# Window-attention phase: new unit order, SBUF pool placement and K/V load timing, with finer pacing of the gate and projection filler through both attention phases

A Trainium2 kernel in Tile, reviewed for correctness before it was run.

## The reference

~~~python
import jax, jax.numpy as jnp
from jax import lax
import numpy as np
D_MODEL = 1024
BATCH = 1
SEQ = 2048
DEPTH = 1
GRID_W = 64
HEAD_DIM = 64
A_HEADS = D_MODEL // (2 * HEAD_DIM)
A_KV_HEADS = A_HEADS // 4
A_WINDOW = 128
A_BLOCK = 128
B_HEADS = D_MODEL // (2 * HEAD_DIM)
B_KH_MAX = 8
B_KW = 16
D_FF = 4 * D_MODEL
EPS = 1e-6
A_WIDTH = A_HEADS * HEAD_DIM
A_KV_WIDTH = A_KV_HEADS * HEAD_DIM
B_WIDTH = B_HEADS * HEAD_DIM
IN_WIDTH = A_WIDTH + 2 * A_KV_WIDTH + 3 * B_WIDTH + 2 * D_MODEL
kernel_name = "hybrid_window_gqa_natten_gated_encoder"
def rms_norm(x, g):
    xf = x.astype(jnp.float32)
    var = jnp.mean(xf * xf, axis=-1, keepdims=True)
    return (xf * lax.rsqrt(var + EPS)).astype(x.dtype) * g
def alibi_slopes(n):
    return 2.0 ** (-8.0 * jnp.arange(1, n + 1, dtype=jnp.float32) / n)
def windowed_gqa(q, k, v, sink):
    b, s, _, d = q.shape
    nb = s // A_BLOCK
    grp = A_HEADS // A_KV_HEADS
    qb = q.reshape(b, nb, A_BLOCK, A_KV_HEADS, grp, d)
    pad = ((0, 0), (A_BLOCK, A_BLOCK), (0, 0), (0, 0))
    kp = jnp.pad(k, pad)
    vp = jnp.pad(v, pad)
    slopes = alibi_slopes(A_HEADS).reshape(A_KV_HEADS, grp)
    sink_f = sink.astype(jnp.float32).reshape(A_KV_HEADS, grp)
    scale = d ** -0.5
    def block(i):
        qi = qb[:, i]
        ki = lax.dynamic_slice_in_dim(kp, i * A_BLOCK, 3 * A_BLOCK, axis=1)
        vi = lax.dynamic_slice_in_dim(vp, i * A_BLOCK, 3 * A_BLOCK, axis=1)
        q_pos = i * A_BLOCK + jnp.arange(A_BLOCK)
        k_pos = (i - 1) * A_BLOCK + jnp.arange(3 * A_BLOCK)
        dist = jnp.abs(q_pos[:, None] - k_pos[None, :])
        valid = (dist <= A_WINDOW) & (k_pos[None, :] >= 0) & (k_pos[None, :] < s)
        sc = jnp.einsum('bqkgd,bskd->bkgqs', qi, ki).astype(jnp.float32) * scale
        sc = sc - slopes[:, :, None, None] * dist.astype(jnp.float32)
        sc = jnp.where(valid, sc, -jnp.inf)
        sink_col = jnp.broadcast_to(sink_f[None, :, :, None, None], sc.shape[:-1] + (1,))
        p = jax.nn.softmax(jnp.concatenate([sc, sink_col], axis=-1), axis=-1)[..., :-1]
        return jnp.einsum('bkgqs,bskd->bqkgd', p.astype(v.dtype), vi)
    out = lax.map(block, jnp.arange(nb))
    return jnp.moveaxis(out, 0, 1).reshape(b, s, A_WIDTH)
def neighborhood_attn(q, k, v, rpb):
    b, s, h, d = q.shape
    rows = s // GRID_W
    kh = min(B_KH_MAX, rows)
    qg = q.reshape(b, rows, GRID_W, h, d)
    kg = k.reshape(b, rows, GRID_W, h, d)
    vg = v.reshape(b, rows, GRID_W, h, d)
    cols = jnp.arange(GRID_W)
    col_start = jnp.clip(cols - B_KW // 2, 0, GRID_W - B_KW)
    col_idx = col_start[:, None] + jnp.arange(B_KW)[None, :]
    dc = col_idx - cols[:, None] + (B_KW - 1)
    rpb_f = rpb.astype(jnp.float32)
    scale = d ** -0.5
    def row(r):
        r0 = jnp.clip(r - kh // 2, 0, rows - kh)
        kr = lax.dynamic_slice_in_dim(kg, r0, kh, axis=1)
        vr = lax.dynamic_slice_in_dim(vg, r0, kh, axis=1)
        kn = kr[:, :, col_idx]
        vn = vr[:, :, col_idx]
        qr = lax.dynamic_index_in_dim(qg, r, axis=1, keepdims=False)
        sc = jnp.einsum('bchd,brckhd->bhcrk', qr, kn).astype(jnp.float32) * scale
        dr = r0 + jnp.arange(kh) - r + (B_KH_MAX - 1)
        bias = rpb_f[:, dr[:, None, None], dc[None, :, :]]
        sc = sc + jnp.transpose(bias, (0, 2, 1, 3))[None]
        p = jax.nn.softmax(sc.reshape(b, h, GRID_W, kh * B_KW), axis=-1)
        p = p.reshape(b, h, GRID_W, kh, B_KW).astype(v.dtype)
        return jnp.einsum('bhcrk,brckhd->bchd', p, vn)
    out = lax.map(row, jnp.arange(rows))
    return jnp.moveaxis(out, 0, 1).reshape(b, s, B_WIDTH)
def setup_inputs(seed: int = 0) -> dict:
    key = jax.random.key(seed)
    ks = jax.random.split(key, 14)
    f32 = jnp.float32
    def nrm(k, shape, scale):
        return jax.random.normal(k, shape, f32) * scale
    return {
        "x": nrm(ks[0], (BATCH, SEQ, D_MODEL), 1.0),
        "norm_mix": 1.0 + nrm(ks[1], (DEPTH, D_MODEL), 0.02),
        "w_in": nrm(ks[2], (DEPTH, D_MODEL, IN_WIDTH), D_MODEL ** -0.5),
        "b_gate": nrm(ks[3], (DEPTH, 2 * D_MODEL), 0.01),
        "sink": nrm(ks[4], (DEPTH, A_HEADS), 0.5),
        "rpb": nrm(ks[5], (DEPTH, B_HEADS, 2 * B_KH_MAX - 1, 2 * B_KW - 1), 0.1),
        "w_proj_a": nrm(ks[6], (DEPTH, A_WIDTH, D_MODEL), A_WIDTH ** -0.5),
        "w_proj_b": nrm(ks[7], (DEPTH, B_WIDTH, D_MODEL), B_WIDTH ** -0.5),
        "w_out": nrm(ks[8], (DEPTH, D_MODEL, D_MODEL), D_MODEL ** -0.5),
        "norm_mlp": 1.0 + nrm(ks[9], (DEPTH, D_MODEL), 0.02),
        "w_up": nrm(ks[10], (DEPTH, D_MODEL, D_FF), D_MODEL ** -0.5),
        "w_down": nrm(ks[11], (DEPTH, D_FF, D_MODEL), D_FF ** -0.5),
        "norm_final": 1.0 + nrm(ks[12], (D_MODEL,), 0.02),
    }
def reference(x, norm_mix, w_in, b_gate, sink, rpb, w_proj_a, w_proj_b, w_out,
              norm_mlp, w_up, w_down, norm_final):
    b, s, _ = x.shape
    sizes = [A_WIDTH, A_KV_WIDTH, A_KV_WIDTH, B_WIDTH, B_WIDTH, B_WIDTH, D_MODEL, D_MODEL]
    offsets = [int(o) for o in np.cumsum(sizes)[:-1]]
    for l in range(DEPTH):
        h = rms_norm(x, norm_mix[l])
        z = h @ w_in[l]
        q_a, k_a, v_a, q_b, k_b, v_b, g_a, g_b = jnp.split(z, offsets, axis=-1)
        y_a = windowed_gqa(q_a.reshape(b, s, A_HEADS, HEAD_DIM),
                           k_a.reshape(b, s, A_KV_HEADS, HEAD_DIM),
                           v_a.reshape(b, s, A_KV_HEADS, HEAD_DIM), sink[l])
        y_b = neighborhood_attn(q_b.reshape(b, s, B_HEADS, HEAD_DIM),
                                k_b.reshape(b, s, B_HEADS, HEAD_DIM),
                                v_b.reshape(b, s, B_HEADS, HEAD_DIM), rpb[l])
        gates = jax.nn.sigmoid((jnp.concatenate([g_a, g_b], axis=-1) + b_gate[l])
                               .astype(jnp.float32)).astype(x.dtype)
        merged = (gates[..., :D_MODEL] * (y_a @ w_proj_a[l])
                  + gates[..., D_MODEL:] * (y_b @ w_proj_b[l]))
        x = x + merged @ w_out[l]
        h2 = rms_norm(x, norm_mlp[l])
        x = x + jnp.square(jax.nn.relu(h2 @ w_up[l])) @ w_down[l]
    return rms_norm(x, norm_final)
_drawn_inputs = setup_inputs
def setup_inputs(seed=0):
    import zlib
    import numpy as np
    out = dict(_drawn_inputs(seed))
    spreads = {}
    factors = {'norm_mix': 8.0,
     'b_gate': 39.19,
     'sink': 8.0,
     'rpb': 6.998,
     'norm_mlp': 9.203,
     'norm_final': 8.252}
    for name, (base, spread) in spreads.items():
        noise = np.random.default_rng([zlib.crc32(name.encode()), seed]).standard_normal(out[name].shape)
        drawn = base * np.exp(spread * noise) if base else spread * noise
        out[name] = __import__('jax').numpy.asarray(drawn.astype(out[name].dtype))
    for name, factor in factors.items():
        out[name] = (out[name] * factor).astype(out[name].dtype)
    return out
~~~

## The kernel before

This version passed the check below.

Parts that the change does not touch are left out, as marked.

~~~python
from contextlib import ExitStack, nullcontext
import concourse.bass as bass
import concourse.tile as tile
from concourse import mybir
from concourse.masks import make_identity
from concourse._compat import with_exitstack
F32 = mybir.dt.float32
F32R = mybir.dt.float32r
AF = mybir.ActivationFunctionType
ALU = mybir.AluOpType
PSUM = bass.MemoryType.PSUM
DRAM = bass.MemoryType.DRAM
D = 1024
S = 2048
HD = 64
AH = 8
BH = 8
FF = 4096
EPS = 1e-6
P = 128
KC = D // P
NB = 4
BT = 512
ROWS = 32
GW = 64
NEG = -1.0e30
O_QA, O_KA, O_VA, O_QB, O_KB, O_VB, O_GA, O_GB = 0, 512, 640, 768, 1280, 1792, 2304, 3328
B_R0 = [0, 4, 12, 20]
B_NR = [12, 16, 16, 12]
B_C0 = [0, 8, 24, 40]
B_W = [24, 32, 32, 24]
B_USE = [(0, 1), (0, 2), (0, 2), (1, 2), (1, 2), (2, 2), (2, 2), (3, 1)]
T_ROWS = 26
T_RO = 12
T_COFF = [8, 8, 8, 15]
T_W = [24, 32, 32, 24]
JT = [0, 1, 1, 2]
IT = [0, 1, 1, 2]
# ... lines 39 to 74 left out
def encoder_layer(ctx, tc, x, norm_mix, w_in, b_gate, sink, rpb, w_pa, w_pb, w_out,
                  norm_mlp, w_up, w_down, norm_final, dist_a, mask_b, out):
    nc = tc.nc
    V, A, G, PE, SY = nc.vector, nc.scalar, nc.gpsimd, nc.tensor, nc.sync
    def pool(name, side=None, space=None, stack=None):
        kw = {"reuse_waits": "tile"} if space is not DRAM else {}
        if side:
            kw["side"] = side
        if space:
            kw["space"] = space
        return (stack or ctx).enter_context(tc.tile_pool(name=name, bufs=1, **kw))
    def pools(stack, side, tags, name):
        return {t: pool(f"{name}_{t}", side=side, stack=stack) for t in tags}
    cp = pool("cp", side="left")
# ... lines 89 to 92 left out
    def psum(tag, bufs):
        n_ps[0] += 1
        return pps[tag].tile([P, 512], F32, tag=tag, bufs=bufs, name=f"{tag}_{n_ps[0]}")
    n_t = [0]
    def T(pl, shape, dt, tag, bufs):
        n_t[0] += 1
        pl = pl[tag] if isinstance(pl, dict) else pl
        return pl.tile(shape, dt, tag=tag, bufs=bufs, name=f"{tag}_{n_t[0]}")
    ident = cp.tile([P, P], F32, name="ident")
    make_identity(nc, ident)
    g_mix = cp.tile([P, KC], F32, name="g_mix")
    bg = cp.tile([P, 24], F32, name="bg")
    sink_t = cp.tile([P, AH], F32, name="sink_t")
    power = cr.tile([P, 1], F32, name="power")
    G.memset(power, -0.5)
    warm = cp.tile([P, 1], F32, name="warm")
# ... lines 109 to 115 left out
    qs_a = [[dp.tile([P, 4, 8, P], F32, name=f"qs_a{g}{m}") for m in range(2)] for g in range(2)]
    ks_a = [dp.tile([2, P, S // 2], F32, name=f"ks_a{m}") for m in range(2)]
    vs_a = [dp.tile([2, P, 8, P], F32, name=f"vs_a{m}") for m in range(2)]
    qs_b = [dp.tile([2, P, 4, 4, P], F32, name=f"qs_b{t}") for t in range(4)]
    ks_b = [dp.tile([2, P, S], F32, name=f"ks_b{t}") for t in range(4)]
    vs_b = [dp.tile([4 * GW, 4, 512], F32, name=f"vs_b{t}") for t in range(4)]
    h1d = [dp.tile([D, BT], F32, name=f"h1d{b}") for b in range(2)]
    zg = [[dp.tile([D, BT], F32, name=f"zg{b}{n}") for n in range(2)] for b in range(NB)]
    zp = [[dp.tile([P, BT], F32, name=f"zp{b}{f}") for f in range(8)] for b in range(NB)]
    h1s = {n: dp.tile([BT, BT], F32, name=f"h1sum{n}") for n in (5, 6, 7, 4)}
    y_a = [dp.tile([256, S], F32, name=f"y_a{g}") for g in range(2)]
    y_b = [dp.tile([P, S], F32, name=f"y_b{t}") for t in range(4)]
    x2d = [dp.tile([BT, D], F32, name=f"x2d{b}") for b in range(NB)]
    tabs = [dp.tile([BH, T_ROWS * w], F32, name=f"tab{n}") for n, w in enumerate((24, 32, 24))]
# ... lines 130 to 138 left out
    def slice_of(parts):
        return split_slice(load_slice(parts), V)
    def load_slice(parts):
        raw = T(wp, [P, KC, P], F32, "raw", 3)
        at = 0
# ... lines 144 to 146 left out
        return raw
    def split_slice(raw, eng=G):
        hl = T(wp, [P, 2, KC, P], F32R, "whl", 2)
        split_weights(raw, hl, eng)
        return hl
    def cols(w, c, n=P):
        return w[:, c : c + n]
    def mm3(ps, lh, ll, rh, rl, first, last):
        PE.matmul(ps, lh, rh, start=first, stop=False)
        PE.matmul(ps, lh, rl, start=False, stop=False)
        PE.matmul(ps, ll, rh, start=False, stop=last)
    def feature_tile(ps, hl, pages):
        hi, lo = pages
        for k in range(KC):
            mm3(ps, hl[:, 0, k, :], hl[:, 1, k, :], hi[k // 4][:, k % 4, :], lo[k // 4][:, k % 4, :],
                k == 0, k == KC - 1)
    last_dma = [None]
    def load_tile(pl, tag, bufs, rows):
        t = T(pl, [P, D], F32, tag, bufs)
        last_dma[0] = SY.dma_start(t, rows).ins
        return t
    def rstd_of(pl, t, jp=None, mean=False, small=False):
        st = T(pl, [P, 4], F32, "st", 4)
        junk = T(pl if jp is None else jp, [P, 512], mybir.dt.bfloat16 if small else F32, "junk", 1)
# ... lines 171 to 177 left out
        return r
    def normalised(pl, tiles, jp=None, by_scalar=False, small=False):
        for t in tiles:
            if by_scalar:
# ... lines 182 to 210 left out
    def split(src, hi, lo, eng):
        A.copy(hi, src)
        return eng.tensor_tensor(out=lo, in0=src, in1=hi.bitcast(F32), op=ALU.subtract).ins
    def mm3s(ps, lh, ll, rh, rl, first, last):
        PE.matmul(ps, lh, rh, start=first, stop=False, skip_group_check=True)
        PE.matmul(ps, lh, rl, start=False, stop=False, skip_group_check=True)
# ... lines 217 to 222 left out
    PAGE = [P, 4, BT]
# ... lines 224 to 231 left out
    def zbank(pl, bufs=1):
        n_ps[0] += 1
        return pl.tile([P, 512], F32, tag="b", bufs=bufs, name=f"zb_{n_ps[0]}")
# ... lines 235 to 248 left out
    class Junk(dict):
        def __missing__(self, tag):
            return self
        def tile(self, *a, **k):
            return in_e()[:, 0]
    def x_tiles(pl, b, bufs):
        out = []
        for t in range(4):
# ... lines 257 to 266 left out
    ORDER = (1, 2, 5, 6, 7, 4, 3)
# ... lines 268 to 340 left out
    def in_result(col, b, src, in_psum):
# ... lines 342 to 353 left out
        else:
# ... lines 355 to 357 left out
            A.dma_start(zg[b][f // 8][(f % 8) * P : (f % 8 + 1) * P, :], t)
    def half_tanh(out, z, f):
        A.activation(out, z, AF.Tanh, scale=0.5, bias=bg[:, f : f + 1])
    def in_quad(c, w, lf, right, ybanks=ypool, zbanks=zpool):
# ... lines 362 to 364 left out
        for n in ORDER:
            hl, (rh, rl) = next(lf), right[n]
            for a in range(na):
# ... lines 368 to 394 left out
                elif n == 3:
                    add(V, u2[a], ps, u2[a])
                    in_result(first, 1, u2[a], False)
            yield
    ORDER_3 = (1, 5, 6, 2, 7, 3, 4)
    def in_seeded(c, w, lf, right, b0=0):
        x, y, z = [None] * 2, [None] * 2, [None] * 2
        u2, c22 = [None] * 2, [None] * 2
        for n in ORDER_3:
            hl, (rh, rl) = next(lf), right[n]
            for a in range(w // P):
# ... lines 406 to 411 left out
                for k in range(4):
                    mm3s(ps, hl[:, 0, k, at], hl[:, 1, k, at], rh[:, k], rl[:, k], k == 0 and n in (1, 5), k == 3)
                first, second = c + a * P, c + w + a * P
                if n == 1:
# ... lines 416 to 423 left out
                elif n == 2:
                    in_result(first, b0, ps, True)
                elif n == 7:
                    add(V, c22[a], ps, c22[a])
                    in_result(second, b0 + 1, c22[a], False)
                elif n == 3:
                    add(V, u2[a], ps, u2[a])
                    in_result(first, b0 + 1, u2[a], False)
                elif n == 4:
                    in_result(second, b0, ps, True)
            yield
    def scaled(out, ps, k):
        A.activation(out, ps, AF.Copy, scale=g_mix[:, k : k + 1])
    def scaled_less(out, ps, k, t):
        V.scalar_tensor_tensor(out=out, in0=ps, scalar=g_mix[:, k : k + 1], in1=t, op0=ALU.mult, op1=ALU.subtract)
    gate_quads = [(O_GA + n * BT, 256) for n in range(4)]
    QUADS = [(O_KA, P), (O_QA, 256), (O_QB, 256), *gate_quads[:2], (O_KB, 256), (O_VB, 256), *gate_quads[2:]]
    SECOND = len(QUADS)
    QUADS += [(O_QA, 256), (O_QB, 256), (O_KB, 256), (O_VB, 256), (O_KA, P)]
    def row_half(c, w, p):
        t = in_raw()[:, :, 0 : 2 * w]
        SY.dma_start(t, w_in[0][p * BT : (p + 1) * BT, c : c + 2 * w].rearrange("(k p) f -> p k f", p=P))
        return t
    tiles = [x_tiles(xp, 0, 8), None]
    with nc.allow_non_contiguous_dma(reason="small per-feature vectors"):
        SY.dma_start(g_mix, norm_mix[0].rearrange("(k p) -> p k", p=P))
    ws0 = [kvw() for _ in range(2)]
    for p in range(2):
        SY.dma_start(ws0[p], w_in[0][p * BT : (p + 1) * BT, O_KA : O_KA + 256].rearrange("(k p) f -> p k f", p=P))
    ws1 = [row_half(*QUADS[1], 0)]
    tiles[1] = x_tiles(xp, 1, 8)
    ws1.append(row_half(*QUADS[1], 1))
    with tc.issue_after(last_dma[0]), nc.allow_non_contiguous_dma(reason="small per-feature vectors"):
        SY.dma_start(bg[:, 0:16], b_gate[0].rearrange("(k p) -> p k", p=P))
        SY.dma_start(sink_t, bcast(sink[0], AH))
    G.tensor_scalar(bg[:, 0:16], bg[:, 0:16], 0.5, 1.0, ALU.mult, ALU.mult)
    normalised(xp, tiles[0])
    right = {n: (in_page[n](), in_page[n]()) for n in (1, 2)}
    tbanks = [(tpool, 2), (zpool[0], 1), (tpool, 2), (zpool[1], 1), (ypool[0], 1), (ypool[1], 1)]
    for k in range(KC):
        ps = zbank(*tbanks[k % 6])
        turned(ps, tiles[0], k)
# ... lines 466 to 472 left out
    next(quad0)
    normalised(xp, tiles[1], by_scalar=True)
    next(quad1)
    next(quad1)
    ops2 = []
    def operands2():
        while True:
            yield ops2.pop(0)
    quad2 = in_quad(*QUADS[2], operands2(), right)
    for p in range(2):
        t = T(xp, [P, D], F32, "xin", 8).rearrange("p (k c) -> p k c", k=4)
        c = QUADS[2][0]
        SY.dma_start(t, w_in[0][p * BT : (p + 1) * BT, c : c + 256].rearrange("(k p) f -> p k f", p=P))
        ops2.append(left_parts(t, 256, V))
        if p == 0:
            with tc.issue_after(last_part[0]):
                for o, h, l in zip(halves(t1), *map(halves, right[1])):
                    add(V, o, h.bitcast(F32), l.bitcast(F32))
        next(quad2)
    for n in (5, 3, 6):
        right[n] = (in_page[n](), in_page[n]())
    def page_parts(n, t, eng):
        for s, h, l in zip(halves(t), *map(halves, right[n])):
            split(s, h, l, eng)
    for k in range(KC):
        ps = zbank(*tbanks[k % 6])
        turned(ps, tiles[1], k)
# ... lines 500 to 511 left out
    s_x.close()
    in_page.update({n: ring(s_z, f"zh{n}", PAGE, F32R, 2, "left") for n in (7, 4)})
    for n in (7, 4):
        right[n] = (in_page[n](), in_page[n]())
    next(quad0)
    next(quad1)
    page_parts(6, t1, V)
    for o, h, l in zip(halves(t1), *map(halves, right[2])):
        add(V, o, h.bitcast(F32), o, ALU.subtract)
        add(V, o, o, l.bitcast(F32))
# ... lines 522 to 530 left out
    s_kv.close()
    xp = {**pools(s_z, "right", ("xin",), "x2"), "st": cp}
    ws = in_weights(*QUADS[2])
    def bias_tables():
        rp = rpb[0]
        for n, (w, lo_rel) in enumerate(((24, -8), (32, -8), (24, -15))):
            tb = in_e()[0:BH].rearrange("h a b -> h (a b)")[:, 0 : T_ROWS * w]
            tb3 = tb.rearrange("h (r w) -> h r w", w=w)
            G.memset(tb, 0.0)
            ncol = min(w, 15 - lo_rel + 1)
            first = 15 + lo_rel
            SY.dma_start(tb3[:, T_RO - 7 : T_RO + 8, 0:ncol], rp[:, :, first : first + ncol])
            G.tensor_scalar(tb, tb, 8.0, 1.0, ALU.mult, ALU.mult)
            SY.dma_start(tabs[n], tb)
    wo_d = {n: dp.tile([2, 2, P, 2, BT], F32, name=f"wo_d{n}") for n in range(1, 8)}
# ... lines 546 to 585 left out
    def h1_page(n, src, p=None):
        pages = in_page[n](), in_page[n]()
        for half in range(2):
            t = own().rearrange("p (k c) -> p k c", k=2)
            SY.dma_start(t, src[half * 256 : (half + 1) * 256].rearrange("(k p) t -> p k t", p=P))
            h, l = (halves(page)[half] for page in pages)
            if p is None:
                split(t, h, l, V)
                continue
            for k in range(2):
                kk = 4 * p + 2 * half + k
                scaled(h[:, k], t[:, k], kk)
                scaled_less(l[:, k], t[:, k], kk, h[:, k].bitcast(F32))
        return pages
    def h1_right(out):
        for n in ORDER_3:
# ... lines 602 to 608 left out
    def in_turn(gens):
        for g in gens:
            yield from g
    right2 = {}
    for q in range(2, len(QUADS)):
        prep, steps, b0 = iter(()), 1, 0
        if q == 5:
# ... lines 616 to 620 left out
        elif q == SECOND - 1:
            prep = h1_right(right2)
        elif q == len(QUADS) - 1:
            prep = h1_last(right2)
        elif q >= SECOND:
# ... lines 626 to 633 left out
        lf = list(in_left(ws, QUADS[q][1], (1, 2) if q == 2 else (), ORDER if q == 2 else ORDER_3))
        if q + 1 < len(QUADS):
            ws = in_weights(*QUADS[q + 1])
        if q in (3, 4):
            xt = x_tiles(xp, q - 1, 3)
            normalised(xp, xt, Junk(), by_scalar=True)
        ops2.extend(lf if q == 2 else ())
        for n, _ in enumerate(quad2 if q == 2 else in_seeded(*QUADS[q], iter(lf), right, b0)):
            for _ in range(steps):
                next(prep, None)
            if q in (3, 4) and n < 4:
                turned_out(h1d[q - 3], in_e().rearrange("p k x -> p (k x)"), xt, n)
        for _ in prep:
            pass
    hp = {2: [[right2[n][z] for n in (1, 2)] for z in range(2)],
          3: [[right2[n][z] for n in ("b12", 3)] for z in range(2)]}
    s_z.close()
    s_zp.close()
    s_pp = ExitStack()
    pps.update({t: pool(f"pp_{t}", space=PSUM, stack=s_pp) for t in ("mm", "s", "pt", "av")})
    s_w = ExitStack()
    wp = pools(s_w, "right", ("raw", "whl", "z"), "w")
    s_a = ExitStack()
    ap_ = pools(s_a, "left", ("ka1", "va1", "qa", "sta", "sa", "ya", "dist", "ph", "pl"), "a")
    ap_.update(pools(s_a, "right", ("biasa0", "va0", "ka0", "biasa1"), "a"))
    dist = T(ap_, [P, 384], F32, "dist", 1)
    SY.dma_start(dist, dist_a)
    bias_a = [None] * 2
    def make_bias_a(g):
        t = T(ap_, [P, 4, 384], F32, f"biasa{g}", 1)
        for h in range(4):
            G.tensor_scalar(t[:, h], dist, 2.0 ** -(4 * g + h + 1), 1.0, ALU.mult, ALU.mult)
        bias_a[g] = t
    done, began = [], []
    kas = [T(ap_, [P, 2, S], F32R, f"ka{g}", 1) for g in range(2)]
    vas = [T(ap_, [P, 16, P], F32R, f"va{g}", 1) for g in range(2)]
    def load_kv(g, m):
        k, kd = kas[g][:, :, m * (S // 2) : (m + 1) * (S // 2)], ks_a[m][g]
        SY.dma_start(k[:, 0].bitcast(F32), kd)
        SY.dma_start(k[0:64, 1].bitcast(F32), kd[64:128])
        SY.dma_start(k[64:128, 1].bitcast(F32), kd[0:64])
        SY.dma_start(vas[g][:, 8 * m : 8 * m + 8].bitcast(F32), vs_a[m][g])
    def attn_a(g, i):
        c0, c1 = (1 if i == 0 else 0), (2 if i == 15 else 3)
        lo, hi = c0 * P, c1 * P
        n = hi - lo
        if bias_a[g] is None:
            make_bias_a(g)
        base = (i - 1) * P
        q = T(ap_, [P, 4, P], F32R, "qa", 3)
        began.append(SY.dma_start(q.bitcast(F32), qs_a[g][i // 8][:, :, i % 8]).ins)
        ka, v = kas[g], vas[g]
        s = T(ap_, [P, 4, 384], F32, "sa", 4)
        st = T(ap_, [P, 8, 4], F32, "sta", 8)
        mx, nm, sm, es, ri = (st[:, k, :] for k in range(5))
        for h in range(4):
            ps = psum("s", 3)
            PE.matmul(ps[:, :n], q[:, h, :], ka[:, 0, base + lo : base + hi], start=True, stop=False)
            PE.matmul(ps[:, :n], q[:, h, :], ka[:, 1, base + lo : base + hi], start=False, stop=True)
            V.tensor_tensor_reduce(out=s[:, h, lo:hi], in0=ps[:, :n], in1=bias_a[g][:, h, lo:hi], scale=1.0,
                                   scalar=sink_t[:, 4 * g + h : 4 * g + h + 1], op0=ALU.add, op1=ALU.max,
                                   accum_out=mx[:, h : h + 1])
        A.activation(nm, mx, AF.Copy, scale=-1.0)
        V.tensor_tensor(out=es, in0=sink_t[:, 4 * g : 4 * g + 4], in1=mx, op=ALU.subtract)
        A.activation(es, es, AF.Exp)
        for h in range(4):
            A.activation(s[:, h, lo:hi], s[:, h, lo:hi], AF.Exp, bias=nm[:, h : h + 1], accum_out=sm[:, h : h + 1])
        V.tensor_tensor(out=sm, in0=sm, in1=es, op=ALU.add)
        V.reciprocal(ri, sm)
        for h in range(4):
            G.tensor_scalar(s[:, h, lo:hi], s[:, h, lo:hi], ri[:, h : h + 1], 0.5, ALU.mult, ALU.mult)
        yield
        po = psum("av", 1)
        for c in range(c0, c1):
            pt = psum("pt", 2)
            for h in range(4):
                PE.transpose(pt[:, h * P : (h + 1) * P], s[:, h, c * P : (c + 1) * P], ident)
            ph = T(ap_, [P, 512], F32R, "ph", 3)
            pl = T(ap_, [P, 512], F32R, "pl", 3)
            A.copy(ph, pt)
            V.tensor_tensor(out=pl, in0=pt, in1=ph.bitcast(F32), op=ALU.subtract)
            PE.matmul(po, v[:, i - 1 + c, :], ph, start=c == c0, stop=False)
            last = PE.matmul(po, v[:, i - 1 + c, :], pl, start=False, stop=c == c1 - 1).ins
        done.append(last)
        t = T(ap_, [64, 512], F32, "ya", 2)
        A.copy(t, po[64:128, :])
        V.tensor_tensor(out=t, in0=po[0:64, :], in1=t, op=ALU.add)
        flush(queue=SY)
        put(y_a[g].rearrange("(h d) t -> d h t", d=64)[:, :, i * P : (i + 1) * P],
            t.rearrange("d (h q) -> d h q", h=4))
    def chain(gens):
        for k, g in enumerate(gens):
            if k + 2 < len(gens):
                next(gens[k + 2])
            if 0 < k < len(gens) - 1:
                next(gens[k + 1])
            yield from g
    def drive(units, live, last, ahead=2):
        for u in units:
            next(u)
            live.append(u)
            if len(live) > ahead:
                next(live.pop(0), None)
        while last and live:
            next(live.pop(0), None)
    def paced(filler, pieces, total, lag):
        for n in pieces:
            at = min(n * 32 // total - lag, 31)
            with tc.issue_after(done[at]) if at >= 0 else nullcontext():
                next(filler, None)
    def gate_tile(f, blocks):
        raw = load_slice([(cols(w_in[0], O_GA + f * P), KC)])
        yield
        hl = split_slice(raw)
        yield
        for b in blocks:
            ps = psum("mm", 2)
            feature_tile(ps, hl, hp[b])
            z = T(wp, [P, 2, BT], F32, "z", 3)[:, 0]
            half_tanh(z, ps, f)
            A.dma_start(zg[b][f // 8][(f % 8) * P : (f % 8 + 1) * P, :], z)
            yield
    ypages = [None] * NB
    def y_page(b):
        hi, lo = (in_page[(1, 2, 6, 3)[b]]() for _ in range(2))
        for g in range(2):
            raw = T(wp, [P, KC, P], F32, "raw", 3).rearrange("p (c a) t -> p c (a t)", c=2)
            SY.dma_start(raw, y_a[g][:, b * BT : (b + 1) * BT].rearrange("(c p) t -> p c t", p=P))
            split(raw, halves(hi)[g], halves(lo)[g], V)
        ypages[b] = hi, lo
    def proj_tile(f):
        raw = load_slice([(cols(w_pa[0], f * P), 4)])
        yield
        hl = T(wp, [P, 2, KC, P], F32R, "whl", 2)
        split(raw[:, 0:4], hl[:, 0, 0:4], hl[:, 1, 0:4], V)
        yield
        for b in (0, 2):
            z = T(wp, [P, 2, BT], F32, "z", 3)
            for j in range(2):
                SY.dma_start(z[:, j], zg[b + j][0][f * P : (f + 1) * P, :])
            for j in range(2):
                if ypages[b + j] is None:
                    y_page(b + j)
                hi, lo = ypages[b + j]
                ps = psum("mm", 2)
                for c in range(4):
                    mm3(ps, hl[:, 0, c, :], hl[:, 1, c, :], hi[:, c], lo[:, c], c == 0, c == 3)
                V.scalar_tensor_tensor(out=z[:, j], in0=z[:, j], scalar=1.0, in1=ps, op0=ALU.add, op1=ALU.mult)
                put(zp[b + j][f], z[:, j])
            yield
    fill = [gate_tile(f, (2, 3)) for f in range(16)] + [proj_tile(f) for f in range(8)]
    for n in (0, 0, 1):
        next(fill[n])
    next(fill[1])
    fill = chain(fill)
    make_bias_a(1)
    live = []
    load_kv(1, 0)
    load_kv(1, 1)
    load_kv(0, 0)
    load_kv(0, 1)
    drive((attn_a(1, i) for i in range(14)), live, False)
    paced(fill, range(11), 22, 3)
    drive((attn_a(g, i) for g in (1, 0) for i in range(14 if g else 0, 16)), live, True)
    paced(fill, range(11, 22), 22, 3)
    del done[:]
    flush(queue=SY)
    s_a.close()
    s_b = ExitStack()
    bp = pools(s_b, "right", ("masks", "qb", "braw0", "biass", "stb", "kb0", "biasl", "braw1", "kb1"), "b")
    bp.update(pools(s_b, "left", ("sb0", "sb1", "sb2", "vb0", "vb1", "vb2", "phb", "plb", "yb"), "b"))
    boff, bstart, btotal = bias_layout()
    last_exp, n_raw = [None], [0]
    yb = T(bp, [P, BT], F32, "yb", 1)
    masks = T(bp, [P, btotal], F32, "masks", 1)
    with tc.issue_after(began[20]):
        SY.dma_start(masks, mask_b)
    jstart = {0: bstart[0], 1: bstart[2], 2: bstart[4]}
    def make_bias_b(h, jt):
        j = (0, 1, 3)[jt]
        w = B_W[j]
        t = T(bp, [P, 40 * w], F32, "biasl" if jt == 1 else "biass", 1 if jt == 1 else 2)
        raw = T(bp, [P, 512], F32, f"braw{(n_raw[0] + 1) % 2 if n_raw[0] > 1 else 0}", 1)[:, : 16 * w]
        n_raw[0] += 1
        first = h * T_ROWS * w + (T_RO - 11) * w + (B_C0[j] - 16 * j - 15 + T_COFF[j])
        src = bass.AP(tabs[jt].tensor, tabs[jt].offset + first, [[w, 8], [1, 16], [1, 16 * w]])
        with tc.issue_after(began[20]):
            SY.dma_start(raw, src)
        for i in (0, 1, 3):
# ... lines 823 to 837 left out
    def attn_b(n_u, h, j, k, bias):
        e, t = h % 2, h // 2
        w, jt = B_W[j], JT[j]
        kp = 4 * w
        q = T(bp, [P, 4, P], F32R, "qb", 3)
        SY.dma_start(q.bitcast(F32), qs_b[t][e][:, :, j])
# ... lines 844 to 851 left out
        for i in range(4):
            n = B_NR[i] * w
            ps = psum("s", 3)
            for z in range(2):
                PE.matmul(ps[:, :n], q[:, i, :],
                          kv[:, z, B_R0[i] // 4 : (B_R0[i] + B_NR[i]) // 4, 4 * B_C0[j] : 4 * (B_C0[j] + w)],
                          start=z == 0, stop=z == 1)
            o = boff[(jt, IT[i])]
            si = T(bp, [P, 512], F32, f"sb{n_u % 3}", 4)
            V.tensor_tensor_reduce(out=si[:, :n], in0=ps[:, :n], in1=bias[:, o : o + n], scale=1.0, scalar=-3.0e38,
                                   op0=ALU.add, op1=ALU.max, accum_out=mx[:, i : i + 1])
            s.append(si)
        A.activation(nm, mx, AF.Copy, scale=-0.125)
        for i in range(4):
            n = B_NR[i] * w
            last_exp[0] = A.activation(s[i][:, :n], s[i][:, :n], AF.Exp, bias=nm[:, i : i + 1], scale=0.125,
                                       accum_out=sm[:, i : i + 1]).ins
        V.reciprocal(ri, sm)
        for i in range(4):
            n = B_NR[i] * w
            G.tensor_scalar(s[i][:, :n], s[i][:, :n], ri[:, i : i + 1], 0.5, ALU.mult, ALU.mult)
        yield
        flush(queue=SY)
        po = psum("av", 1)
        first = True
        for pair in range(4):
            pt = psum("pt", 2)
            at, pieces = 0, []
            for c in (2 * pair, 2 * pair + 1):
                i0, ni = B_USE[c]
                for i in range(i0, i0 + ni):
                    rr = (4 * c - B_R0[i]) * w
                    PE.transpose(pt[:kp, at + (i - i0) * P : at + (i - i0 + 1) * P], s[i][:, rr : rr + kp], ident)
                pieces.append((c, i0, ni, at))
                at += ni * P
            ph = T(bp, [P, 512], F32R, "phb", 3)
            pl = T(bp, [P, 512], F32R, "plb", 3)
            A.copy(ph[:kp, :at], pt[:kp, :at])
            V.tensor_tensor(out=pl[:kp, :at], in0=pt[:kp, :at], in1=ph[:kp, :at].bitcast(F32), op=ALU.subtract)
            if pair == 0:
                pieces.reverse()
            for c, i0, ni, o in pieces:
                for z, src in enumerate((ph, pl)):
                    last = PE.matmul(po[:, i0 * P : (i0 + ni) * P], v[:kp, c, :],
                              src[:kp, o : o + ni * P], start=first, stop=(c == 7 and z == 1),
                              skip_group_check=True).ins
                    first = False
        done.append(last)
        at = n_u % 2 * 64
        y = yb[at : at + 64]
        A.copy(y, po[64 - at : 128 - at, :])
        V.tensor_tensor(out=y, in0=po[at : at + 64, :], in1=y, op=ALU.add)
        put(y_b[t].rearrange("(e d) (i j t) -> e d i j t", e=2, i=4, j=4)[e, :, :, j, :],
            y.rearrange("d (i t) -> d i t", i=4))
    def all_b():
        for h in range(BH):
            k = load_k(h)
            for n, j in enumerate((0, 3, 1, 2) if h == 0 else range(4)):
                if j != 2:
                    bias = make_bias_b(h, JT[j])
                u = attn_b(4 * h + n, h, j, k, bias)
                next(u)
                yield u
    def ahead_of(units, n):
        ready = []
        for u in units:
            ready.append(u)
            if len(ready) > n:
                yield ready.pop(0)
        yield from ready
    units = ahead_of(all_b(), 1)
    drive((next(units) for _ in range(15)), live, False)
    paced(fill, range(11), 21, 3)
    flush(queue=SY)
    drive(units, live, True)
    flush(queue=SY)
    s_b.close()
    s_pg = ExitStack()
    p4 = pools(s_pg, "right", ("yraw",), "m")
    ring_r = ring(s_pg, "pgr", [P, 2, 2, BT], F32R, 4)
    p4.update(pools(s_pg, "right", ("z",), "m"))
    ring_l = [None]
    def load_y(m):
        ys = {}
        for j in range(2):
            ys[j] = [ring_r() for _ in range(2)]
            for c in range(4):
                raw = T(p4, [P, BT], F32, "yraw", 4)
                SY.dma_start(raw, y_b[c][:, (2 * m + j) * BT : (2 * m + j + 1) * BT])
                t = ys[j][c // 2]
                hc, lc = (t[:, z, c % 2].rearrange("p (r j c) -> p j r c", r=8, j=4) for z in range(2))
                raw = flipped(raw)
                A.copy(hc, raw)
                V.tensor_tensor(out=lc, in0=raw, in1=hc.bitcast(F32), op=ALU.subtract)
            yield ys
    first_y = load_y(0)
    for _ in range(2):
        next_y = next(first_y)
    paced(fill, range(11, 26), 21, 3)
    flush(queue=SY)
    s_h.close()
    s_pp.close()
    pms = [pool(f"pm{i}", space=PSUM) for i in range(8)]
    n_b = [0]
    def bank_at(i):
        n_b[0] += 1
        return pms[i].tile([P, 512], F32, tag="b", bufs=1, name=f"b_{n_b[0]}")
    h2d = [dp.tile([D, BT], F32, name=f"h2d{b}") for b in range(NB)]
    s_wo = ExitStack()
    p4x = pools(s_wo, "left", ("junk", "gt", "ht", "xr"), "m")
    s_m = ExitStack()
    ring_l[0] = ring(s_m, "pgl", [P, 2, 2, BT], F32R, 6, "left")
    p4x.update(pools(s_m, "left", ("m0", "m1", "m2", "m3"), "m"))
    p4x["st"] = cp
    gain = turned_gain(T(p4x, [P, P], F32, "gt", 1), norm_mlp)
    with nc.allow_non_contiguous_dma(reason="small per-feature vectors"):
        SY.dma_start(g_mix, norm_mlp[0].rearrange("(k p) -> p k", p=P))
    n_bank = [0]
# ... lines 970 to 972 left out
    ats = [None] + [[dp.tile([P, 2, BT], F32, name=f"at{n}_{k}") for k in range(16)] for n in range(1, 8)]
    s_up = ExitStack()
    up_page, up_rings = {}, {}
    def up_homes(*tags):
        made = {}
        for t in tags:
# ... lines 979 to 982 left out
            if t[:2] == "bh":
                up_page[int(t[2])] = made[t]
        up_rings.update(made)
    n_whl = [0]
    def up_whl():
        n_whl[0] += 1
        return (up_rings["whla"] if n_whl[0] % 3 == 1 else up_rings["whlb"])()
    def up_weights(q, behind=None):
        ws = []
        for p in range(2):
            w = up_rings["raw"]()
            with tc.issue_after(behind) if behind else nullcontext():
                SY.dma_start(w, w_up[0][p * BT : (p + 1) * BT, q * BT : (q + 1) * BT].rearrange("(k p) f -> p k f", p=P))
            ws.append(w)
        return ws
    def up_left(ws, behind=None):
# ... lines 999 to 1002 left out
    def up_left_steps(ws, out, behind=None):
        a11, a21 = ws[0][:, :, 0:256], ws[0][:, :, 256:512]
        a12, a22 = ws[1][:, :, 0:256], ws[1][:, :, 256:512]
        def parts(src, eng):
            hl = up_whl()
            split(src, hl[:, 0], hl[:, 1], eng)
            return hl
        with tc.issue_after(behind) if behind else nullcontext():
            out[1] = parts(a11, V)
        yield
        s1 = up_rings["S"]()
        with tc.issue_after(behind) if behind else nullcontext():
            add(V, s1, a21, a22)
        out[5] = parts(s1, V)
# ... lines 1017 to 1030 left out
    h2s_d = {n: dp.tile([BT, BT], F32, name=f"h2sum{n}") for n in (5, 6, 7, 4)}
    h2p_d = {n: [dp.tile([BT, BT], F32, name=f"h2part{n}{z}") for z in range(2)] for n in (1, 5)}
# ... lines 1033 to 1035 left out
    def parts_ahead(n):
        src = h2d[2] if n == 1 else h2s_d[n]
        for k in range(4):
            lo, hi = up_rings["chunk"](), up_rings["chunk"]()
            with tc.issue_after(stored[0]) if k == 0 and stored[0] else nullcontext():
                SY.dma_start(lo, src[k * P : (k + 1) * P, :])
            yield
# ... lines 1043 to 1048 left out
    def ahead(k):
        b = {}
        for j, p in ((0, 0), (1, 0), (1, 1), (0, 1)):
            b[p, j] = up_rings["chunk"]()
            with tc.issue_after(stored[0]):
                SY.dma_start(b[p, j], h2d[2 + j][p * BT + k * P : p * BT + (k + 1) * P, :])
            by_gain(b[p, j], 4 * p + k)
# ... lines 1056 to 1061 left out
    def up_right(m):
# ... lines 1063 to 1069 left out
        def parts(n, src):
            hi, lo = up_page[n](), up_page[n]()
            for s, h, l, e in zip(halves(src), halves(hi), halves(lo), (V, V)):
                last = split(s, h, l, e)
            right[n] = (hi, lo)
            page_done[0] = last
        def less(out, a, c):
            for o, x, y in zip(halves(out), halves(a), halves(c)):
                add(V, o, x, y, ALU.subtract)
        def made(n):
# ... lines 1080 to 1082 left out
        def loaded(n):
            right[n] = up_page[n](), up_page[n]()
            for t, d in zip(right[n], h2p_d[n]):
                SY.dma_start(t.bitcast(F32), d.rearrange("(k p) t -> p k t", p=P))
        if m:
# ... lines 1088 to 1123 left out
    def up_quad(m, q, lf, right, spread):
        x, y, z = [None] * 2, [None] * 2, [None] * 2
        c1, u2, c11, c22 = [None] * 2, [None] * 2, [None] * 2, [None] * 2
        def plus(out, ps, c):
            return add(V, by_token(out), by_place(ps), by_token(c))
        def keep(n, a, c):
            stored[0] = SY.dma_start(ats[n][2 * q + a][:, m], c).ins
        for n in (1, 5, 6, 2, 7, 4, 3):
            hl, (rh, rl) = lf[n], right[n]
            last = None
            for a in range(2):
                if n == 1:
# ... lines 1136 to 1142 left out
                for k in range(4):
                    mm3s(ps, hl[:, 0, k, at], hl[:, 1, k, at], rh[:, k], rl[:, k], k == 0 and n in (1, 5, 6), k == 3)
                if n == 1:
                    c1[a] = up_rings["c"]()
                    A.copy(by_token(c1[a]), by_place(ps))
                elif n == 6:
                    u2[a] = up_rings["c"]()
                    last = plus(u2[a], ps, c1[a])
                elif n == 2:
                    c11[a] = up_rings["c"]()
                    squared(c11[a], ps)
                    keep(1, a, c11[a])
                elif n == 7:
                    c22[a] = up_rings["c"]()
                    plus(c22[a], ps, c1[a])
                    last = plus(c22[a], z[a], c22[a])
                    squared(c22[a])
                    keep(4, a, c22[a])
                elif n == 4:
                    last = plus(c1[a], ps, c1[a])
                    squared(c1[a])
                    keep(2, a, c1[a])
                elif n == 3:
                    a11, a12, a21, a22 = c11[a], c1[a], u2[a], c22[a]
                    last = plus(a21, ps, a21)
                    squared(a21)
                    s1, s2, s4 = up_rings["c"](), up_rings["c"](), up_rings["c"]()
# ... lines 1170 to 1176 left out
                    keep(3, a, s4)
            if last:
                with tc.issue_after(last):
                    next(spread, None)
    started = []
# ... lines 1182 to 1194 left out
    ORDER_O = (1, 2, 5, 6, 3, 7, 4)
# ... lines 1196 to 1357 left out
    X, Y, Z, W = ([r() for _ in range(8)] for r in rows)
    SY.dma_start(gf, bcast(norm_final, D))
    G.tensor_scalar(gf, gf, float(D) ** 0.5, 1.0, ALU.mult, ALU.mult)
    def left(n, k, part=None):
        raw, hl = da(), dah()
        use = slice(0, 2) if part is None else slice(part, part + 1)
# ... lines 1364 to 1479 left out
_INS = ["x", "norm_mix", "w_in", "b_gate", "sink", "rpb", "w_proj_a", "w_proj_b", "w_out",
        "norm_mlp", "w_up", "w_down", "norm_final"]
_OUTS = [((1, 2048, 1024), "float32")]
def kernel(**inputs):
# ... lines 1484 to 1492 left out
    for name, a in named:
        arrays[f"in_{name}_dram"] = a
        args.append(nc.dram_tensor(f"in_{name}_dram", a.shape, _mybir.dt.from_np(a.dtype), kind="ExternalInput").ap())
    for i, (shape, dtype) in enumerate(_OUTS):
        dt = _mybir.dt.from_np(_np.dtype(dtype))
        args.append(nc.dram_tensor(f"out_{i}_dram", shape, dt, kind="ExternalOutput").ap())
# ... lines 1499 to 1504 left out
~~~

## The change

The change spreads the gate and projection matmuls more evenly between the attention units. The filler now yields every few matmuls, and each piece but the first few of each phase is placed behind a transpose mark (`marks`), several of which are recorded per attention unit. Group 0 of the window attention runs between two parts of group 1, so that its right-hand buffers come free early for the next phase, and the second halves of K and V load behind the first units. The last two gate tiles run as a pair with block 3 first, so that the pages of block 3 free up before the projection needs its first pages.

~~~diff
--- before.py
+++ after.py
@@ -653,19 +653,19 @@
     pps.update({t: pool(f"pp_{t}", space=PSUM, stack=s_pp) for t in ("mm", "s", "pt", "av")})
     s_w = ExitStack()
     wp = pools(s_w, "right", ("raw", "whl", "z"), "w")
     s_a = ExitStack()
-    ap_ = pools(s_a, "left", ("ka1", "va1", "qa", "sta", "sa", "ya", "dist", "ph", "pl"), "a")
-    ap_.update(pools(s_a, "right", ("biasa0", "va0", "ka0", "biasa1"), "a"))
+    ap_ = pools(s_a, "left", ("dist", "sta", "qa", "biasa1", "ka1", "va1", "sa", "ya", "ph", "pl"), "a")
+    ap_.update(pools(s_a, "right", ("biasa0", "va0", "ka0"), "a"))
     dist = T(ap_, [P, 384], F32, "dist", 1)
     SY.dma_start(dist, dist_a)
     bias_a = [None] * 2
     def make_bias_a(g):
         t = T(ap_, [P, 4, 384], F32, f"biasa{g}", 1)
         for h in range(4):
             G.tensor_scalar(t[:, h], dist, 2.0 ** -(4 * g + h + 1), 1.0, ALU.mult, ALU.mult)
         bias_a[g] = t
-    done, began = [], []
+    marks, began = [], []
     kas = [T(ap_, [P, 2, S], F32R, f"ka{g}", 1) for g in range(2)]
     vas = [T(ap_, [P, 16, P], F32R, f"va{g}", 1) for g in range(2)]
     def load_kv(g, m):
         k, kd = kas[g][:, :, m * (S // 2) : (m + 1) * (S // 2)], ks_a[m][g]
@@ -706,16 +706,16 @@
         po = psum("av", 1)
         for c in range(c0, c1):
             pt = psum("pt", 2)
             for h in range(4):
-                PE.transpose(pt[:, h * P : (h + 1) * P], s[:, h, c * P : (c + 1) * P], ident)
+                last = PE.transpose(pt[:, h * P : (h + 1) * P], s[:, h, c * P : (c + 1) * P], ident).ins
+            marks.append(last)
             ph = T(ap_, [P, 512], F32R, "ph", 3)
             pl = T(ap_, [P, 512], F32R, "pl", 3)
             A.copy(ph, pt)
             V.tensor_tensor(out=pl, in0=pt, in1=ph.bitcast(F32), op=ALU.subtract)
             PE.matmul(po, v[:, i - 1 + c, :], ph, start=c == c0, stop=False)
-            last = PE.matmul(po, v[:, i - 1 + c, :], pl, start=False, stop=c == c1 - 1).ins
-        done.append(last)
+            PE.matmul(po, v[:, i - 1 + c, :], pl, start=False, stop=c == c1 - 1)
         t = T(ap_, [64, 512], F32, "ya", 2)
         A.copy(t, po[64:128, :])
         V.tensor_tensor(out=t, in0=po[0:64, :], in1=t, op=ALU.add)
         flush(queue=SY)
@@ -735,28 +735,41 @@
             if len(live) > ahead:
                 next(live.pop(0), None)
         while last and live:
             next(live.pop(0), None)
-    def paced(filler, pieces, total, lag):
-        for n in pieces:
-            at = min(n * 32 // total - lag, 31)
-            with tc.issue_after(done[at]) if at >= 0 else nullcontext():
-                next(filler, None)
-    def gate_tile(f, blocks):
-        raw = load_slice([(cols(w_in[0], O_GA + f * P), KC)])
-        yield
-        hl = split_slice(raw)
-        yield
-        for b in blocks:
-            ps = psum("mm", 2)
-            feature_tile(ps, hl, hp[b])
-            z = T(wp, [P, 2, BT], F32, "z", 3)[:, 0]
-            half_tanh(z, ps, f)
-            A.dma_start(zg[b][f // 8][(f % 8) * P : (f % 8 + 1) * P, :], z)
-            yield
+    def paced(filler, given, total, span, lag, tail=0, last=False):
+        while given[0] < total:
+            at = given[0] * (span + lag) // (total - tail) - lag
+            if at >= len(marks):
+                if not last:
+                    return
+                at = len(marks) - 1
+            with tc.issue_after(marks[at]) if at >= 0 else nullcontext():
+                next(filler)
+            given[0] += 1
+    def in_chunks(ps, hl, pages):
+        hi, lo = pages
+        for k in range(KC):
+            mm3(ps, hl[:, 0, k, :], hl[:, 1, k, :], hi[k // 4][:, k % 4, :], lo[k // 4][:, k % 4, :],
+                k == 0, k == KC - 1)
+            if k % 2 and k < KC - 1:
+                yield
+    def gate_tiles(*fs):
+        raws = [load_slice([(cols(w_in[0], O_GA + f * P), KC)]) for f in fs]
+        yield
+        hls = [split_slice(raw) for raw in raws]
+        yield
+        for b in (3, 2) if len(fs) > 1 else (2, 3):
+            for f, hl in zip(fs, hls):
+                ps = psum("mm", 2)
+                yield from in_chunks(ps, hl, hp[b])
+                z = T(wp, [P, 2, BT], F32, "z", 3)[:, 0]
+                half_tanh(z, ps, f)
+                A.dma_start(zg[b][f // 8][(f % 8) * P : (f % 8 + 1) * P, :], z)
+                yield
     ypages = [None] * NB
     def y_page(b):
-        hi, lo = (in_page[(1, 2, 6, 3)[b]]() for _ in range(2))
+        hi, lo = (in_page[(6, 3, 1, 2)[b]]() for _ in range(2))
         for g in range(2):
             raw = T(wp, [P, KC, P], F32, "raw", 3).rearrange("p (c a) t -> p c (a t)", c=2)
             SY.dma_start(raw, y_a[g][:, b * BT : (b + 1) * BT].rearrange("(c p) t -> p c t", p=P))
             split(raw, halves(hi)[g], halves(lo)[g], V)
@@ -777,27 +790,33 @@
                 hi, lo = ypages[b + j]
                 ps = psum("mm", 2)
                 for c in range(4):
                     mm3(ps, hl[:, 0, c, :], hl[:, 1, c, :], hi[:, c], lo[:, c], c == 0, c == 3)
+                    if c == 1:
+                        yield
                 V.scalar_tensor_tensor(out=z[:, j], in0=z[:, j], scalar=1.0, in1=ps, op0=ALU.add, op1=ALU.mult)
                 put(zp[b + j][f], z[:, j])
-            yield
-    fill = [gate_tile(f, (2, 3)) for f in range(16)] + [proj_tile(f) for f in range(8)]
+                yield
+    fill = [gate_tiles(f) for f in range(14)] + [gate_tiles(14, 15)] + [proj_tile(f) for f in range(8)]
     for n in (0, 0, 1):
         next(fill[n])
     next(fill[1])
     fill = chain(fill)
     make_bias_a(1)
-    live = []
+    live, given = [], [0]
+    units_a = [(1, i) for i in range(5)] + [(0, i) for i in range(16)] + [(1, i) for i in range(5, 16)]
     load_kv(1, 0)
-    load_kv(1, 1)
+    drive((attn_a(g, i) for g, i in units_a[:2]), live, False)
     load_kv(0, 0)
-    load_kv(0, 1)
-    drive((attn_a(1, i) for i in range(14)), live, False)
-    paced(fill, range(11), 22, 3)
-    drive((attn_a(g, i) for g in (1, 0) for i in range(14 if g else 0, 16)), live, True)
-    paced(fill, range(11, 22), 22, 3)
-    del done[:]
+    drive((attn_a(g, i) for g, i in units_a[2:8]), live, False)
+    with tc.issue_after(began[5]):
+        load_kv(0, 1)
+        load_kv(1, 1)
+    drive((attn_a(g, i) for g, i in units_a[8:14]), live, False)
+    paced(fill, given, 84, 92, 12)
+    drive((attn_a(g, i) for g, i in units_a[14:]), live, True)
+    paced(fill, given, 84, 92, 12, last=True)
+    del marks[:]
     flush(queue=SY)
     s_a.close()
     s_b = ExitStack()
     bp = pools(s_b, "right", ("masks", "qb", "braw0", "biass", "stb", "kb0", "biasl", "braw1", "kb1"), "b")
@@ -880,24 +899,24 @@
             for c in (2 * pair, 2 * pair + 1):
                 i0, ni = B_USE[c]
                 for i in range(i0, i0 + ni):
                     rr = (4 * c - B_R0[i]) * w
-                    PE.transpose(pt[:kp, at + (i - i0) * P : at + (i - i0 + 1) * P], s[i][:, rr : rr + kp], ident)
+                    last = PE.transpose(pt[:kp, at + (i - i0) * P : at + (i - i0 + 1) * P], s[i][:, rr : rr + kp], ident)
                 pieces.append((c, i0, ni, at))
                 at += ni * P
+            marks.append(last.ins)
             ph = T(bp, [P, 512], F32R, "phb", 3)
             pl = T(bp, [P, 512], F32R, "plb", 3)
             A.copy(ph[:kp, :at], pt[:kp, :at])
             V.tensor_tensor(out=pl[:kp, :at], in0=pt[:kp, :at], in1=ph[:kp, :at].bitcast(F32), op=ALU.subtract)
             if pair == 0:
                 pieces.reverse()
             for c, i0, ni, o in pieces:
                 for z, src in enumerate((ph, pl)):
-                    last = PE.matmul(po[:, i0 * P : (i0 + ni) * P], v[:kp, c, :],
+                    PE.matmul(po[:, i0 * P : (i0 + ni) * P], v[:kp, c, :],
                               src[:kp, o : o + ni * P], start=first, stop=(c == 7 and z == 1),
-                              skip_group_check=True).ins
+                              skip_group_check=True)
                     first = False
-        done.append(last)
         at = n_u % 2 * 64
         y = yb[at : at + 64]
         A.copy(y, po[64 - at : 128 - at, :])
         V.tensor_tensor(out=y, in0=po[at : at + 64, :], in1=y, op=ALU.add)
@@ -920,9 +939,10 @@
                 yield ready.pop(0)
         yield from ready
     units = ahead_of(all_b(), 1)
     drive((next(units) for _ in range(15)), live, False)
-    paced(fill, range(11), 21, 3)
+    given = [0]
+    paced(fill, given, 108, 128, 4, 10)
     flush(queue=SY)
     drive(units, live, True)
     flush(queue=SY)
     s_b.close()
@@ -946,9 +966,9 @@
             yield ys
     first_y = load_y(0)
     for _ in range(2):
         next_y = next(first_y)
-    paced(fill, range(11, 26), 21, 3)
+    paced(fill, given, 108, 128, 4, 10, True)
     flush(queue=SY)
     s_h.close()
     s_pp.close()
     pms = [pool(f"pm{i}", space=PSUM) for i in range(8)]
~~~

## The check

The check is the build for the chip, then a run in the instruction-level simulator with its race detector on. The run must end, and the outputs must be finite and agree with the reference within bounds. The ways it can end:

A. it passes
B. a data race: two accesses to the same memory (SBUF, PSUM or DRAM) that nothing orders, a PSUM bank conflict among them
C. a semaphore race: a wait that different increments can meet, or an increment or clear that is not ordered with a wait and can change what the wait sees
D. deadlock or hang: instructions wait on each other for ever, whether the build finds the cycle, the simulator stops, or the run times out
E. NaN or inf turns up in an output or on the way
F. wrong values: finite, but they differ from the reference by more than the check allows
G. a read of memory that was never written or still holds another tile's data, or an access out of bounds
H. the build refuses the kernel: no space, an operand or instruction that the hardware rules do not allow, or a check of the builder such as low-precision accumulation
I. the chip stops the program with an error

## The review, before the run

**Filler step count.** `paced` now calls `next(filler)` with no default, so running past the end would raise StopIteration.
- `in_chunks` yields at k = 1, 3, 5, and one more yield follows the store, so a tile and block take 4 steps. Fourteen single tiles give 14·8 = 112 and the pair gives 16, which makes 128.
- A `proj_tile` yields twice for each of four blocks, so eight of them give 64.
- The total is 192, and the calls ask for 84 + 108 = 192. The last step lands on the last yield, and nothing stands after it.

**Mark indices.**
- Window attention appends 32·3 − 4 = 92 marks. At `given` = 83 the index is 8632//84 − 12 = 90, which is in range.
- The first pacing call there sees 34 marks (12 finished units) and stops after 38 steps.
- Neighbourhood attention appends 32·4 = 128 marks. From step 98 the index reaches 128, and the `last` branch clamps it to 127.
- The first call there sees 52 marks and stops after 42 steps, inside the pair's last group. Stopping inside a group is harmless: the open sum keeps its own "mm" bank, and attention uses the "s", "pt" and "av" banks (2+3+2+1 = 8). The skill page on PSUM puts the clearing done by a group's first matmul at one bank, so interleaved groups do not disturb each other.

**K/V halves.**
- Units before index 8 reach at most (1,4), columns 384 to 768, and (0,2). All of that lies in half 0.
- `load_kv(0, 1)` and `load_kv(1, 1)` are traced before unit (0,3). The first reader across column 1024 is (0,7), columns 768 to 1152. Unit (1,5) and later units follow too.
- `began[5]` exists by then, since eight entries have been appended. `began[20]` is now (0,15), the last reader of the right-hand tiles, which suits the mask and bias loads of the next phase.

**Output coverage.** `units_a` holds 5 + 16 + 11 = 32 units, and every column of both `y_a` tiles is stored. The `flush(queue=SY)` after `del marks[:]` comes before any `y_page`, because the projection starts only at step 44 of the second phase.

**SBUF space.** `biasa1` moves from the right stack to the left. The set of tags and their sizes is unchanged, so the sum of the two sides is unchanged. `make_bias_a(0)` still runs on demand.

**Weight slots: the place deserving least trust.**
- At chain index 13 the pair's second step splits two `whl` tiles while tile 13's `whl` still has all its readers ahead in the code. That is three live tiles in two slots.
- Tile 14's `whl` takes tile 12's slot. Tile 15's first write must wait for tile 13's matmuls. Those need only a written `whl`, the `hp` pages, "mm" banks and "z" slots, and none of these depends on tile 15. The scheduler can place them first.
- Likewise the first projection's `whl` waits for the pair's third group, and the second projection's waits for the fourth. Neither wait closes a cycle.

**Raw slots.** With three slots, raw 13, 14 and 15 fill them, and the first projection's raw takes slot 13 after its split. During `y_page` one slot is held by the third projection's raw and two circulate.

**Pages.** `y_page` permutes rings 6, 3, 1, 2. All gate readers of `hp` are traced earlier, so a mismatch would only add waiting.

**Ordering edges.** `issue_after` on a transpose constrains only PE instructions of the filler. No attention instruction depends on the filler, so no edge closes a loop.

**DMA and races.** Cross-queue order comes from tile dependencies; the new edges only add ordering. The skill page on DMA requires a completion wait between a DMA's write and a dependent DMA's read. The `y_a` and `zg` reads have one through their DRAM tiles.

**Numerics.** Operands, the hi/lo splits and the accumulation order inside each sum are the same.

**Residual doubts.** `PE.transpose(...)` must return an object with `.ins`, as `PE.matmul` did. No line left out may still name `done`.

Chances: A 87%, B 2%, C 1%, D 4%, E 0.5%, F 1%, G 1.5%, H 2.5%, I 0.5%.

Forecast: A.

## The result

The version passed the check. It also gave the right result on a Trainium2 chip.

## An earlier try

An earlier version of this change read memory that it had not written, or went out of bounds:

~~~text
RuntimeError: Attempt to read data for sbuf tensor ka0_475_4519 (id: 478) accessed memory that's potentially conflicting with
  - zwhl_462_4299 (line 100, id: 465)
~~~

From that version to this one:

~~~diff
--- before.py
+++ after.py
@@ -801,22 +801,23 @@
         next(fill[n])
     next(fill[1])
     fill = chain(fill)
     make_bias_a(1)
     live, given = [], [0]
     units_a = [(1, i) for i in range(5)] + [(0, i) for i in range(16)] + [(1, i) for i in range(5, 16)]
     load_kv(1, 0)
     drive((attn_a(g, i) for g, i in units_a[:2]), live, False)
     load_kv(0, 0)
-    drive((attn_a(g, i) for g, i in units_a[2:14]), live, False)
-    with tc.issue_after(began[6]):
+    drive((attn_a(g, i) for g, i in units_a[2:8]), live, False)
+    with tc.issue_after(began[5]):
         load_kv(0, 1)
         load_kv(1, 1)
+    drive((attn_a(g, i) for g, i in units_a[8:14]), live, False)
     paced(fill, given, 84, 92, 12)
     drive((attn_a(g, i) for g, i in units_a[14:]), live, True)
     paced(fill, given, 84, 92, 12, last=True)
     del marks[:]
     flush(queue=SY)
     s_a.close()
     s_b = ExitStack()
     bp = pools(s_b, "right", ("masks", "qb", "braw0", "biass", "stb", "kb0", "biasl", "braw1", "kb1"), "b")
     bp.update(pools(s_b, "left", ("sb0", "sb1", "sb2", "vb0", "vb1", "vb2", "phb", "plb", "yb"), "b"))
~~~

## Which parts matter

Each of these was run through the same check:

- the change without its part at lines 657 to 658 (from `ap_ = pools(s_a, "left", ("ka1", "va1", "qa", "sta", "sa", "ya", "dist`) of the kernel before: passed the check

## Why

**K and V halves.** This is the riskiest place, and the earlier try decides it. Unit (g, i) reads K columns (i − 1)·128 to (i + 2)·128, clipped at the ends, so (0,6) stops at 1024 and (0,7) reads 768 to 1152. `units_a` holds (0,7) at index 12.

The earlier try traced `units_a[2:14]` before `load_kv(0, 1)`. The scores of (0,7) and (0,8) were therefore traced against columns of `ka0` that no earlier instruction had written. The build-and-run check answered with the read of `ka0` that conflicts with `zwhl`, an earlier tile in those bytes. Dependencies follow code order, so a load traced later cannot become the producer of that read.

The present version stops at `units_a[2:8]`, whose last unit is (0,2), loads the second halves of both groups, and only then drives indices 8 to 13. The line `with tc.issue_after(began[5]):` gives only issue order. The data order comes from tracing the load first. `began` has eight entries by then, so index 5 exists and so would the old index 6. A version that changed only the position or only the index was not run.

**Filler count.** `chain` consumes the two leading yields of every generator ahead of time, apart from those consumed by the four explicit `next` calls. What remains is 8 steps for each of 14 single tiles, 16 for the pair and 8 for each of 8 projections: 112 + 16 + 64 = 192. The two totals are 84 and 108. One step too many would raise StopIteration in `next(filler)`. One too few would leave out the filler's last step, and with it the `put` of the last projection result. Neither slip was run.

**Mark index.** The first phase makes 92 marks and its highest index is 90. The second makes 128; from step 98 the formula asks for 128 or more, and `at = len(marks) - 1` clamps it. `del marks[:]` and `given = [0]` restart the second phase.

**Weight slots.** `hls = [split_slice(raw) for raw in raws]` writes two `whl` tiles while tile 13's `whl` is still needed, with two slots for the tag. In code order the waiter, the second split of the pair, stands before the holder's last readers, tile 13's matmuls. It waits for those matmuls. They need nothing that the pair writes, so the scheduler can place them first. A matmul of tile 13 that depended on the pair would have closed a cycle. The passing build shows that none does.

**PSUM.** An interrupted filler group keeps its sum in an "mm" bank, while attention uses "s", "pt" and "av". The eight banks are one per slot, so another group's start does not clear the open sum.

**Pages and projection input.** The projections start at step 44 of the second phase. The `flush(queue=SY)` that follows `del marks[:]` is traced earlier, so `y_page` reads rows whose stores come earlier in code.

**Pool order.** The run without lines 657 to 658, with the old left and right placement, also passed. The new placement is therefore not what makes the version correct.

**Not settled.** The ring permutation (6, 3, 1, 2) and the block order (3, 2) of the pair were not run separately. Lines that are left out decide which ring holds which block. The evidence does not show what time the change gains.

## On a chip

The version also gave the right result on a Trainium2 chip, so for that run little stays open. In general the Trainium skill, page "PSUM — Partial Sum Buffer", says that the chip does not arbitrate two engines on one bank and quadrant but raises an error. That new timing on the chip would differ from the simulator's here is shown by nothing.

## The review in hindsight

The forecast was right. The deciding step is "The first reader across column 1024 is (0,7), columns 768 to 1152", set beside "`load_kv(0, 1)` and `load_kv(1, 1)` are traced before unit (0,3)". That is exactly the line between this version and the earlier try, which traced (0,7) and (0,8) before the load and failed on `ka0`.

Naming the two-slot `whl` pair as the least trusted place was reasonable, and its argument (the holder's matmuls need nothing from the waiter) was borne out.

One real gap: the step count says "a tile and block take 4 steps" without saying what becomes of the two bare yields at the head of each generator. `chain` and the four explicit `next` calls consume them, and only that makes 192 correct; counted naively, the sum would not have matched the two totals.

The space argument, "the sum of the two sides is unchanged", fits the run with the old placement, which passed as well.

## What to carry to other kernels

When a load is split into parts and moved among units of work, compute for each unit the index range it reads, and check that each part is traced before the first unit, in code order, that reads any of it. An issue-order edge on a load does not repair a read that is traced before it. The earlier try failed on two units too many ahead of the load, and moving the load earlier, with an adjusted issue edge, passed.
